# A change to a kernel

A Trainium2 kernel in raw Bass. Each change is traced through the code before it is run; then its result is given, and at the end why.

## The inputs

From the reference program:

~~~python
D_MODEL = 2048
BATCH = 1
SEQ = 256
DEPTH = 1
CHUNK = 64
Q_BLOCK = 128
HEAD_DIM = 128
D_MIX = D_MODEL
D_SB = D_MIX // 2
D_CH = D_MIX - D_SB
N_HEADS_SB = D_SB // HEAD_DIM
N_HEADS_CH = D_CH // HEAD_DIM
LEFT_CHUNKS = 8
BAND = LEFT_CHUNKS + 1
REL_CLIP = 256
N_REL = REL_CLIP + CHUNK
D_IN = 4 * D_SB + 4 * D_CH
NORM_EPS = 1e-6
NEG_BIG = -1e30
MLA_NOPE = 128
MLA_ROPE = 64
MLA_V = 128
MLA_HEADS = D_MODEL // MLA_V
MLA_Q_RANK = 768
MLA_KV_RANK = 512
MLA_QK = MLA_NOPE + MLA_ROPE
ROPE_THETA = 10000.0
SWA_HEAD_DIM = 64
SWA_HEADS = D_MODEL // SWA_HEAD_DIM
SWA_KV_HEADS = 4
SWA_GROUP = SWA_HEADS // SWA_KV_HEADS
WINDOW = 128
BLOCK = 128
REL_BUCKETS = 32
REL_MAX_DIST = 128
D_FF = 5632
CONV_WIDTH = 3
EPS = 1e-6
NEG = -1e30
MLA_IN = MLA_Q_RANK + MLA_KV_RANK + MLA_ROPE
SWA_Q = SWA_HEADS * SWA_HEAD_DIM
SWA_KV = SWA_KV_HEADS * SWA_HEAD_DIM
N_BRANCH = 2
IN_COLS = MLA_IN + SWA_Q + 2 * SWA_KV + N_BRANCH * D_MODEL
_drawn_inputs = setup_inputs
def setup_inputs(seed=0):
    out = dict(first_inputs(seed))
    for name, value in second_inputs(seed + 1).items():
        if name != "x":
            out[name + "_2"] = value
    return out
def setup_inputs(seed=0):
    import zlib
    import numpy as np
    out = dict(_drawn_inputs(seed))
    spreads = {}
    factors = {'norm_g': 6.122,
     'q_norm_g': 8.0,
     'k_norm_g': 8.0,
     'rel_bias': 8.0,
     'g_q_lat_2': 50.392,
     'g_kv_lat_2': 23.096,
     'sinks_2': 56.128,
     'conv_b_2': 200.0,
     'c_2': 3.509,
     'w_ada_2': 3.298,
     'b_ada_2': 8.0,
     'g_pre_mix_2': 8.0,
     'g_post_mix_2': 8.0,
     'w_in_2': 4.818,
     'w_uq_2': 5.144,
     'w_ukv_2': 4.839,
     'rel_bias_2': 44.38,
     'w_o_2': 4.82,
     'g_pre_ffn_2': 8.0,
     'g_post_ffn_2': 8.0,
     'w_up_2': 4.689,
     'conv_w_2': 4.679,
     'w_down_2': 4.686}
    for name, (base, spread) in spreads.items():
        noise = np.random.default_rng([zlib.crc32(name.encode()), seed]).standard_normal(out[name].shape)
        drawn = base * np.exp(spread * noise) if base else spread * noise
        out[name] = __import__('jax').numpy.asarray(drawn.astype(out[name].dtype))
    for name, factor in factors.items():
        out[name] = (out[name] * factor).astype(out[name].dtype)
    return out
~~~

## The kernel

This version passes the check below. Parts that the changes do not touch are left out, as marked.

~~~python
from contextlib import ExitStack, contextmanager
import numpy as np
import concourse.bass as bass
from concourse import mybir
F32 = mybir.dt.float32
F32R = mybir.dt.float32r
BF16 = mybir.dt.bfloat16
ALU = mybir.AluOpType
ACT = mybir.ActivationFunctionType
AX = mybir.AxisListType
ds = bass.ds
P = 128
SEQ = 256
ST = SEQ // P
D = 2048
KT = D // P
PANEL = 512
SLOTS = KT // 2
AHEAD = 3
RING = 4
EPS = 1e-6
NEG = -1e30
HD = 128
N_A = N_B = 8
CHUNK = 64
REL_CLIP = 256
N_REL = REL_CLIP + CHUNK
# ... lines 28 to 30 left out
SWA_H, SWA_G, SWA_D, WINDOW, BUCKETS = 32, 4, 64, 128, 32
BAND = 2 * WINDOW
FF = 5632
FT = FF // P
TOEP = 384
# ... lines 36 to 39 left out
SH1, SC1, GT1, SH2, SC2, GT2 = range(6)
class Tally:
    def __init__(self, eng, credits):
        self.eng, self.credits = eng, credits
# ... lines 44 to 47 left out
        if self.i is not None and key in self.stride:
# ... lines 49 to 52 left out
    def ready(self, sem, k=1):
        return self._next(("ready", sem.name), k) + self.credits.get(sem.name, 0)
    def free(self, sem, k=1):
        return self._next(("free", sem.name), k)
    def skip(self, sem, k=1, what="ready"):
        self._next((what, sem.name), k)
    @contextmanager
    def loop(self, n, **strides):
        keys = {}
        for name, k in strides.items():
            what, sem = name.split("_", 1)
            keys[(what, sem)] = k
        before = dict(self.count)
        with self.eng.Fori(0, n) as i:
            self.i, self.stride = i, keys
            yield i
            self.i = None
        for key in {*self.count, *keys}:
            moved = self.count.get(key, 0) - before.get(key, 0)
            if moved != keys.get(key, 0):
                raise ValueError(f"{key}: moved {moved}, stride {keys.get(key, 0)}")
            self.count[key] = before.get(key, 0) + n * moved
def block_kernel(nc, x, norm_g, w_in, q_norm_g, k_norm_g, rel_bias, w_out, c_2, w_ada_2, b_ada_2,
# ... lines 76 to 79 left out
    with ctx:
        def sb(name, shape, dt=F32):
            return ctx.enter_context(nc.sbuf_tensor(name, shape, dt))
        semaphores = {}
        credits = {"chunk_used": RING, "acc_free0": 1, "acc_free1": 1,
# ... lines 85 to 97 left out
        aT_hi, aT_lo = aT[:, :, 0, :], aT[:, :, 1, :]
# ... lines 99 to 104 left out
        X = rows(0, D)
        QKV_B = rows(0, 3 * N_B * HD)
        QKV_A = rows(6144, 3 * N_A * HD)
        ADA_1 = arena[:, 12288:12288 + 2 * D]
        ADA_SC2 = arena[:, 16384:16384 + D]
# ... lines 110 to 115 left out
        QS = rows(14336, SWA_H * SWA_D)
# ... lines 117 to 119 left out
        MIX = rows(4096, D)
        G_MIX = arena[:, 8192:8192 + D]
# ... lines 122 to 125 left out
        B_MIX = arena[:, 4096:4096 + D]
        ADA_GT1 = arena[:, 6144:6144 + D]
# ... lines 128 to 157 left out
        GATES = (rows(18432, PANEL), rows(12288, PANEL))
        squares = sb("squares", [P, 4 * ST])
# ... lines 160 to 162 left out
        PS = ctx.enter_context(nc.psum_tensor("PS", [P, 8, 512], F32))
        B_T, B_S0, B_S1, B_P, B_O = 2, 3, 4, 5, 7
        B_G = 6
# ... lines 166 to 176 left out
        win_dram = nc.dram_tensor("window_bias", (SWA_H, TOEP), F32, kind="Internal").ap()
# ... lines 178 to 181 left out
        acc_free = [sem("acc_free0"), sem("acc_free1")]
        gate_ready = sem("gate_ready")
        gates_used = sem("gates_used")
# ... lines 185 to 201 left out
        rows_ready = sem("rows_ready")
        rows_T = sem("rows_T")
        aT_hi_ready, aT_ready = sem("aT_hi_ready"), sem("aT_ready")
# ... lines 205 to 228 left out
        def give(eng, *names):
            for name in names:
                eng.nop().then_inc(semaphores[name], credits[name])
# ... lines 232 to 241 left out
        block = ctx.enter_context(nc.Block())
        PE_PANEL = dict(ready_lo_ready=8, free_acc_free0=1, free_acc_free1=1)
        LANDED = {f"ready_landed{r}": 16 for r in range(RING)}
        ACT_PANEL = dict(**{k: 2 * v for k, v in LANDED.items()}, free_chunk_used=8)
        DVE_PANEL = dict(ready_hi_ready=8)
# ... lines 247 to 252 stand in the diff
            return None if odd or who is None else (*who, j % 4)
        FINAL_ORDER = ((0, 0), (0, 1), (0, 2), (0, 3), (1, 0), (1, 2), (1, 1), (1, 3))
        BY_PE = ((1, 2), (1, 3))
        N_PANELS = 16 + 4 + 3 + 1 + 4 + 4 + 4 + 4
        UQ, N_UQ, N_UKV = 4 * (HD + ROPE), 4 * QT, 4 * VT
        @block.sync
        def _(sp):
            T = Tally(sp, credits)
            n_raw, n_ada, n_bias = [0], [0], [0]
            def load(src, first=False):
# ... lines 263 to 270 left out
                else:
                    dst = dst[:, 0:src.shape[1]]
                sp.dma_start(dst, src).then_inc(landed[m % RING], 16)
            def load_chunk(w, j, c0, first=False, width=PANEL):
                load(w[2 * P * j:2 * P * (j + 1), ds(c0, width)].rearrange("(k p) n -> p k n", p=P), first)
            def load_ada(row, c0):
                j = n_ada[0] % 2
# ... lines 278 to 301 stand in the diff
                sp.dma_start(X[:, :, a:b], x[0, :, a:b].rearrange("(s p) n -> p s n", p=P)).then_inc(x_landed[j], 16)
                if j < RING:
                    load_chunk(W_IN, j, C_B0, first=True)
            def g1_ada(kt0):
                def beside(i, slot):
                    if slot % 2 == 0:
                        load_ada(i * P + kt0 * P, (SH1, SC1)[slot // 4] * D + 1024 * (slot // 2 % 2))
                return beside
            def chunk_bias(h):
                b = n_bias[0] % 2
                n_bias[0] += 1
                sp.wait_ge(bias_used, T.free(bias_used))
                for q0 in (0, CHUNK):
                    first, end = 2 * P * b + CHUNK - q0, 2 * P * (b + 1)
                    src = bass.AP(rel_bias.tensor, h * N_REL, [[1, CHUNK], [1, end - first]])
                    sp.dma_start(bias[q0:q0 + CHUNK, first:end], src).then_inc(bias_landed[b], 16)
            def ada_and_bias(i, slot):
                if slot < 2:
                    chunk_bias(i * 2 + slot)
                g1_ada(6)(i, slot)
            def first_ada(slot):
                if slot in (0, 1, 3, 4):
                    load_ada(0, 1024 * (slot - slot // 3))
            panel(W_IN, C_B0, upto(W_IN, C_B0 + PANEL), first_ada)
            panels(5, W_IN, C_B0 + PANEL, upto(W_IN, 0), g1_ada(1), free_ada_done=4)
# ... lines 327 to 339 stand in the diff
            panel(W_IN2, PANEL, lambda j: load_chunk(W_IN2, j, 2 * PANEL, width=LAT - 2 * PANEL), lambda slot: sc2(1, slot))
            panel(W_IN2, 2 * PANEL, upto(W_IN2, C_KVS), lambda slot: sc2(2, slot), LAT - 2 * PANEL)
            def load_uq(j):
                load(w_uq_2[0, P * (j % QT):P * (j % QT + 1), UQ * (j // QT):UQ * (j // QT + 1)])
# ... lines 344 to 358 left out
            def load_up(j, c0):
                src = w_up_2[0, 4 * P * (j // 2):4 * P * (j // 2 + 1), ds(c0 + (j % 2) * FF, 2 * P)]
# ... lines 361 to 387 left out
            for k, (s, b) in enumerate(FINAL_ORDER):
                cols = slice(PANEL * b, PANEL * (b + 1))
# ... lines 390 to 393 left out
                sp.dma_start(out[0, s * P:(s + 1) * P, cols], X[:, s, cols]).then_inc(stored, 16)
            sp.wait_ge(stored, 16 * 4 * ST)
        @block.gpsimd
        def _(pool):
# ... lines 398 to 416 left out
            nc.gpsimd.memset(ADA_1, 0.0).then_inc(acc_zeroed, 1)
            for t, r, src, n in [(0, C_PREMIX, g_pre_mix_2, KT),
# ... lines 419 to 422 left out
                nc.gpsimd.dma_start(PARAM[r:r + n, t, :], src.rearrange("a (r n) -> (a r) n", n=P)).then_inc(par_landed, 16)
# ... lines 424 to 428 left out
            nc.gpsimd.memset(ADA_SC2, 0.0).then_inc(acc_zeroed, 1)
            pool.wait_ge(win_ready, 1)
            nc.gpsimd.dma_start(win_dram[:, 0:383], expanded).then_inc(win_stored, 16)
            def stage_sb(h):
                pool.wait_ge(sb_transposed, T.free(sb_transposed))
                nc.gpsimd.tensor_copy(stage[:, :, 0, :], QKV_A[:, :, ds(h * HD, HD)])
                nc.gpsimd.tensor_copy(stage[:, :, 1, :], QKV_A[:, :, ds(h * HD + N_A * HD, HD)])\
                    .then_inc(sb_staged, 1)
            pool.wait_ge(acc_free[1], credits["acc_free1"] + 9)
            pool.wait_ge(qk_transposed, credits["qk_transposed"] + N_B)
# ... lines 439 to 445 stand in the diff
            nc.gpsimd.memset(bias[:, 0:384], 0.0).then_inc(pool_step, 1)
            pool.wait_ge(pool_step, 15)
            select(bias[:, 0:P], ALU.is_ge, 0, 1, -1, NEG).then_inc(mask_ready, 1)
            select(bias[:, 2 * P:3 * P], ALU.is_ge, 0, 1, -1, NEG).then_inc(mask_ready, 1)
            def rope(dst, src, heads, done):
# ... lines 451 to 457 left out
                nc.gpsimd.tensor_tensor(dst[:, :, 0:w], src, cosT[:, :, 0:w], ALU.mult).then_inc(pool_step, 1)
# ... lines 459 to 467 left out
            pool.wait_ge(rows_ready, 4)
            for s in range(ST):
                nc.gpsimd.dma_start(x1_dram[s * P:(s + 1) * P, :], X[:, s, :]).then_inc(x_saved, 16)
            pool.wait_ge(rope_landed, 64)
            pool.wait_ge(acc_free[1], credits["acc_free1"] + 16 + 4 + 3)
# ... lines 473 to 482 left out
            def stage_mla(pair):
                pool.wait_ge(qk_transposed, T.free(qk_transposed))
# ... lines 485 to 490 left out
            pool.wait_ge(o_ready, credits["o_ready"] + N_B + MLA_H // 2)
            nc.gpsimd.memset(ADA_GT1, 0.0).then_inc(acc_zeroed, 1)
            def stage_swa(group, j):
                pool.wait_ge(qk_transposed, T.free(qk_transposed))
# ... lines 495 to 500 left out
            pool.wait_ge(acc_free[1], credits["acc_free1"] + 16 + 4 + 4 + 1)
            def window_bias(pair):
                b = pair % 2
                pool.wait_ge(bias_used, T.free(bias_used))
                src = bass.AP(win_dram.tensor, 2 * pair * TOEP, [[1, P], [TOEP, 2], [1, BAND]])
# ... lines 506 to 510 left out
            pool.wait_ge(s_read, credits["s_read"] + N_B + MLA_H)
# ... lines 512 to 533 left out
        def _(act):
            T = Tally(act, credits)
            n = [0]
            def split(width=PANEL):
                m = n[0]
                n[0] += 1
                act.wait_ge(landed[m % RING], T.ready(landed[m % RING], 16))
                act.wait_ge(chunk_used, T.free(chunk_used))
                nc.scalar.activation(part_of(w_hi, m, width), part_of(raw, m, width), ACT.Copy).then_inc(hi_ready, 1)
# ... lines 543 to 546 left out
            def square(src, total):
                width = src.shape[-1]
                dst = s_sb[:, :, :].rearrange("p a b -> p (a b)")[:, 0:width] if width <= Q_RANK else \
                    PS[:, B_S1:B_S1 + 2, :].rearrange("p b n -> p (b n)")[:, 0:width]
                nc.scalar.activation(dst, src, ACT.Square, accum_out=total).then_inc(act_step, 1)
                act.wait_ge(act_step, T.ready(act_step))
# ... lines 553 to 558 left out
            def columns_hi(j, dst, gain=None, shift=None, banks=B_T):
                act.wait_ge(rows_T, T.ready(rows_T))
                bank = PS[:, banks + j % 4, :]
                if gain is None:
                    last = nc.scalar.activation(dst[:, 2 * j:2 * j + 2, :], bank.rearrange("p (k t) -> p k t", k=2),
                                                ACT.Copy)
                else:
                    for k in range(2):
                        last = nc.scalar.activation(dst[:, 2 * j + k, :], bank[:, SEQ * k:SEQ * (k + 1)],
                                                    ACT.Identity, bias=shift(2 * j + k), scale=gain(2 * j + k))
                last.then_inc(aT_hi_ready, 1)
            def first_panel(*columns, out=None, **banks):
                for slot in range(SLOTS):
                    for j in COLUMNS[slot]:
                        columns_hi(j, *columns, **banks)
                    if out is not None and slot == SLOTS - 1:
                        out()
                    split()
# ... lines 577 to 645 left out
            def inv_x(s):
# ... lines 647 to 653 left out
            def gate(func, gates=GATES[1], row_scale=None):
                nc.scalar.activation(spare[:], zero_c[:], func).then_inc(act_step, 1)
                act.wait_ge(act_step, T.ready(act_step))
                act.wait_ge(gates_used, T.free(gates_used))
                for s in range(ST):
                    products(s)
                    nc.scalar.activation(gates[:, s, :], PS[:, s, :], func,
                                         scale=row_scale(s) if row_scale else 1.0).then_inc(acc_free[s], 1)
            SP_ = ACT_PANEL
# ... lines 663 to 708 left out
            GATED = dict(**SP_, ready_acc_ready=1, ready_chunk_used=8)
# ... lines 710 to 737 left out
            def panel(start=None, before=None, func=None, gates=GATES[1], ahead=0, more=0):
                for slot in range(SLOTS):
                    if slot >= ahead:
                        split()
                    if slot == SLOTS - 1 and func is not None:
                        gate(func, gates, inv_x if func == ACT.Silu else None)
                        for _ in range(more):
                            split()
# ... lines 746 to 762 stand in the diff
                    split()
                x1_squares(i + 1)
            act.nop().then_inc(var_ready, 1)
            T.skip(acc_ready, 4)
            T.skip(chunk_used, 4 * SLOTS)
# ... lines 768 to 775 left out
            for slot in range(SLOTS):
                if slot == SLOTS - 1:
                    for s in range(ST):
                        products(s)
                        nc.scalar.activation(KR[:, s, :], PS[:, s, LAT - 2 * PANEL - ROPE:LAT - 2 * PANEL], ACT.Copy)
                        nc.scalar.activation(LATR[:, s, 2 * PANEL:LAT], PS[:, s, 0:LAT - 2 * PANEL], ACT.Copy)\
                            .then_inc(acc_free[s], 1)
# ... lines 783 to 795 left out
            for g in range(4):
                for k in range(QT):
# ... lines 798 to 806 left out
                    if g == 0 and k < 4:
                        part, s = divmod(k, ST)
                        act.wait_ge(acc_free[s], 1 + 16 + 4 + 3)
# ... lines 810 to 830 left out
            panel(("mla", 0))
            with T.loop(3, **SP_, **PAIRS) as i:
                panel(("mla", i + 1), ("mla", i))
            T.skip(acc_ready, 4)
            T.skip(chunk_used, 4 * SLOTS)
            panel(("swa", 0), ("mla", 3), ACT.Sigmoid)
# ... lines 837 to 853 stand in the diff
                mix_squares(p)
                split()
            def x2_square(j):
                s, half = j // 2, j % 2
                act.wait_ge(x2_ready, j + 1)
                square(X[:, s, 1024 * half:1024 * (half + 1)], squares[:, 2 * s + half:2 * s + half + 1])
# ... lines 860 to 882 left out
            def taps(pair, b, summed=None):
                act.wait_ge(conv_sum, summed or T.ready(conv_sum))
                act.wait_ge(y_done, T.free(y_done))
# ... lines 886 to 890 left out
            def silu(b):
                act.wait_ge(conv_d, T.ready(conv_d))
                nc.scalar.activation(conv_g[b], conv_g[b], ACT.Silu).then_inc(conv_s, 1)
# ... lines 894 to 957 left out
        def _(dve):
            T = Tally(dve, credits)
            n = [0]
            def split(width=PANEL):
                m = n[0]
                n[0] += 1
                dve.wait_ge(hi_ready, T.ready(hi_ready))
                nc.vector.tensor_tensor(part_of(w_lo, m, width), part_of(raw, m, width),
                                        part_of(w_hi, m, width).bitcast(F32), ALU.subtract).then_inc(lo_ready, 1)
# ... lines 967 to 976 left out
            def gated(s, squares=False):
# ... lines 978 to 1016 left out
            def mod_sums(part, bank):
                dve.wait_ge(ada_cols, T.ready(ada_cols))
                total = tmp_b[:, 0, :]
                link(nc.vector.tensor_reduce(total, PS[:, bank:bank + 4, :].rearrange("p b (k n) -> p (b k) n", k=4),
                                             AX.X, ALU.add))
                nc.vector.tensor_tensor(mod[:, part, :], total, col[:, C_ADA + KT * part:C_ADA + KT * (part + 1)],
                                        ALU.add).then_inc(mod_ready, 1)
                T.skip(mod_ready)
# ... lines 1025 to 1043 left out
            def row_mean(s, parts):
# ... lines 1045 to 1047 left out
                nc.vector.tensor_scalar(v, v, 1.0 / D, EPS, ALU.mult, ALU.add).then_inc(std_ready, 1)
# ... lines 1049 to 1051 left out
            def diagonals(at, n=ST):
# ... lines 1053 to 1055 left out
                last.then_inc(rows_ready, 2)
            def columns_lo(j, dst, hi, gain=None, shift=None, banks=B_T):
                dve.wait_ge(aT_hi_ready, T.ready(aT_hi_ready))
                bank = PS[:, banks + j % 4, :]
                if gain is not None and shift is None:
# ... lines 1061 to 1064 left out
                    last.then_inc(aT_ready, 1)
                    T.skip(aT_ready)
                    return
                if gain is not None:
                    dve.wait_ge(aT_ready, T.ready(aT_ready, 0))
                    for k in range(2):
                        last = nc.vector.tensor_scalar(full[:, SEQ * k:SEQ * (k + 1)], bank[:, SEQ * k:SEQ * (k + 1)],
                                                       gain(2 * j + k), shift(2 * j + k), ALU.mult, ALU.add)
                    link(last)
                    bank = full
# ... lines 1075 to 1080 stand in the diff
                               [list(whole.ap[0])] + ([[BAND, heads]] if heads > 1 else []) + [[-1, n]])
            def first_panel(beside, *columns, out=None, **banks):
                for slot in range(SLOTS):
                    for j in COLUMNS[slot]:
                        columns_lo(j, *columns, **banks)
                    if out is not None and slot == SLOTS - 1:
                        out()
                    split()
                    beside(slot)
            def softmax(kind, scale, i=None, j=None):
                b = None if j is None else j % 2
                dve.wait_ge(scores_done, T.ready(scores_done))
                dve.wait_ge(p_transposed, T.free(p_transposed))
# ... lines 1094 to 1119 left out
                if kind == "swa":
                    nc.vector.scalar_tensor_tensor(
                        out=smx[:, 4:8].rearrange("p (t e) -> p t e", t=ST), in0=top, scalar=-1.0,
                        in1=minus_sink[:, :, ds(i * 8 + 2 * j, 2)], op0=ALU.mult, op1=ALU.min).then_inc(nm_full, 1)
# ... lines 1124 to 1143 left out
            def stage_b(h):
                dve.wait_ge(qk_transposed, T.free(qk_transposed))
                src = QKV_B[:, :, 0:2 * N_B * HD].rearrange("p s (k n) -> p s k n", k=2)[:, :, :, ds(h * HD, HD)]
                r = inv_b[:, :, :].rearrange("p s (k h) -> p s k h", k=2)[:, :, :, ds(h, 1)].to_broadcast([P, ST, 2, HD])
                nc.vector.tensor_tensor(stage[:], src, r, ALU.mult).then_inc(stage_full, 1)
# ... lines 1149 to 1172 left out
            def ada_piece(acc, p, slot, kt0):
                if slot % 2 == 0:
                    ada(acc, slot // 2 % 2, p * 2 + (kt0 + slot // 4))
# ... lines 1176 to 1259 left out
            for p, (start, before) in enumerate(((("sb", 0), None), (("sb", 1), ("sb", 0)), (None, ("sb", 1)),
                                                 (None, None))):
                for slot in range(SLOTS):
                    split()
                    heads(slot, start, before)
# ... lines 1265 to 1289 stand in the diff
                        add_out((i + 2) * PANEL)
                    split()
                    ada_piece(ADA_SC2, i + 2, slot, 0)
            gain(0, C_PREMIX, SC1)
            mean(0, [D], 4)
# ... lines 1295 to 1353 left out
            def panel(p, start, before, out, acc=None):
                for slot in range(SLOTS):
                    split()
                    if acc is not None:
                        ada_piece(acc, p, slot, 0)
                    elif slot == SLOTS - 1:
                        out(p)
                    heads(slot, start, before)
                if acc is not None:
                    out(p)
# ... lines 1364 to 1370 left out
            def gate_mla(p):
# ... lines 1372 to 1375 left out
                last.then_inc(gates_used, 1)
# ... lines 1377 to 1380 left out
            with T.loop(3, **OUTP, **HEADS4, ready_win_landed0=32, ready_win_landed1=32, ready_bias_used=4,
                        ready_acc_free0=1, ready_acc_free1=1, ready_dve_step=8) as i:
                panel(i + 1, ("swa", i + 1), ("swa", i), gate_mla, ADA_GT1)
            dve.wait_ge(acc_zeroed, 4)
            def gate_swa(p):
                for s in range(ST):
                    gated(s)
                    o = QS[:, s, ds(p * PANEL, PANEL)]
                    link(nc.vector.tensor_tensor(o, o, GATES[1][:, s, :], ALU.mult))
# ... lines 1390 to 1404 stand in the diff
                ada_piece(ADA_SH2[1], 0, slot, 8)
                if slot in (3, 6):
                    half = slot // 6
# ... lines 1408 to 1414 stand in the diff
            def o_out(i, rows=range(ST)):
# ... lines 1416 to 1425 stand in the diff
                    ada_piece(ADA_SH2[1], p, slot, 8)
                o_out(p)
                split()
            for slot in range(SLOTS - 2):
# ... lines 1430 to 1432 left out
            def residual(s):
                inverse_rms(s, 1)
                dve.wait_ge(acc_free[s], 1 + N_PANELS)
                for half in range(2):
                    cols = slice(1024 * half, 1024 * (half + 1))
                    nc.vector.scalar_tensor_tensor(out=X[:, s, cols], in0=MIX[:, s, cols], scalar=stat[:, 8 + s:9 + s],
                                                   in1=X[:, s, cols], op0=ALU.mult, op1=ALU.add).then_inc(x2_ready, 1)
# ... lines 1440 to 1470 left out
            def y_split(kt, slot):
                dve.wait_ge(y_hi, T.ready(y_hi))
                nc.vector.tensor_tensor(aT_lo[:, slot, :], YT[:, ds(kt, 1), :].rearrange("p a t -> p (a t)"),
                                        aT_hi[:, slot, :].bitcast(F32), ALU.subtract).then_inc(y_ready, 1)
# ... lines 1475 to 1491 left out
            first_panel(lambda slot: None, aT_lo, aT_hi, lambda k: gains[:, 1, k:k + 1], lambda k: mod[:, SH2, k:k + 1],
                        banks=B_UP1)
# ... lines 1494 to 1544 left out
            def final(s, b):
                cols = slice(PANEL * b, PANEL * (b + 1))
# ... lines 1547 to 1568 left out
        def _(pe):
# ... lines 1570 to 1578 left out
            def chunk(slot, kts, a_hi=None, a_lo=None, width=PANEL, k0=0, bank=0, wait=True):
                a_hi, a_lo = a_hi or aT_hi, a_lo or aT_lo
                m = n[0] % RING
                n[0] += 1
                pe.wait_ge(lo_ready, T.ready(lo_ready))
                wh = w_hi[:, m, :].rearrange("p (k n) -> p k n", k=2)
                wl = w_lo[:, m, :].rearrange("p (k n) -> p k n", k=2)
                for s in range(ST):
                    if slot == 0 and wait:
                        pe.wait_ge(acc_free[s], T.free(acc_free[s]))
                    for k in range(2):
                        kt = 2 * slot + k
                        mm = three(PS[:, bank + s, 0:width], a_hi[:, k0 + kt, s * P:(s + 1) * P], a_lo[:, k0 + kt, s * P:(s + 1) * P],
                                   wh[:, k, 0:width], wl[:, k, 0:width], kt == 0, kt == kts - 1)
                    if slot == kts // 2 - 1 and s == 0:
                        mm.then_inc(acc_ready, 1)
                mm.then_inc(chunk_used, 1)
            def row_by_row(slots, bank):
                at = [(n[0] + j) % RING for j in range(len(slots))]
                n[0] += len(slots)
                for s in range(ST):
                    for slot, m in zip(slots, at):
                        wh = w_hi[:, m, :].rearrange("p (k n) -> p k n", k=2)
                        wl = w_lo[:, m, :].rearrange("p (k n) -> p k n", k=2)
                        if s == 0:
                            pe.wait_ge(lo_ready, T.ready(lo_ready))
                        for k in range(2):
                            kt = 2 * slot + k
                            mm = three(PS[:, bank + s, :], aT_hi[:, kt, s * P:(s + 1) * P], aT_lo[:, kt, s * P:(s + 1) * P],
                                       wh[:, k, :], wl[:, k, :], False, kt == KT - 1)
                        if s == 1:
                            mm.then_inc(chunk_used, 1)
                        elif slot == SLOTS - 1:
                            mm.then_inc(acc_ready, 1)
            def keep_busy(n, bank):
                for _ in range(n):
                    pe.transpose(PS[:, bank, 0:P], ident[:], ident[:])
            def transpose_group(j, src, scale=None, banks=B_T):
                for k in range(2):
                    for s in range(ST):
                        dst = PS[:, banks + j % 4, SEQ * k + P * s:SEQ * k + P * (s + 1)]
                        if scale is None:
                            tr = pe.transpose(dst, src(s, 2 * j + k), ident[:])
                        else:
                            tr = pe.matmul(dst, src(s, 2 * j + k), diag[:, scale(2 * j + k) + s, :], start=True,
                                           stop=True)
                tr.then_inc(rows_T, 1)
            def first_panel(src, scale=None, banks=B_T, step=None):
                def plain(slot, columns):
                    columns(slot + 1)
                    chunk(slot, KT)
                step = step or plain
                pe.wait_ge(rows_ready, T.ready(rows_ready, 2))
                base = T.ready(aT_ready, 8) - 8
                for j in range(4):
                    transpose_group(j, src, scale, banks)
                for slot in range(SLOTS):
# ... lines 1636 to 1641 stand in the diff
                                   stop=True)
                mm.then_inc(spread_done, 1)
            def ada_transpose(acc, bank):
                for k in range(KT):
                    tr = pe.transpose(PS[:, bank + k // 4, P * (k % 4):P * (k % 4 + 1)], acc[:, P * k:P * (k + 1)],
                                      ident[:])
                tr.then_inc(ada_cols, 1)
# ... lines 1649 to 1652 left out
            def head_T(kind, j=0):
                pe.wait_ge(stage_full, T.ready(stage_full))
                pe.wait_ge(qkT_full, T.free(qkT_full))
# ... lines 1656 to 1664 left out
            def mla_S(i, j):
                if j % 2 == 0:
                    pe.wait_ge(qkT_full, T.ready(qkT_full))
                pe.wait_ge(s_read, T.free(s_read))
# ... lines 1669 to 1675 left out
            def head_S(kind):
                pe.wait_ge(qkT_full, T.ready(qkT_full))
                pe.wait_ge(s_read, T.free(s_read))
# ... lines 1679 to 1685 left out
            def head_P(kind):
                pe.wait_ge(p_done, T.ready(p_done))
                pe.wait_ge(pT_full, T.free(pT_full))
# ... lines 1689 to 1692 left out
            def head_O(kind, v, heads=1, w=HD):
                pe.wait_ge(pT_full, T.ready(pT_full))
                pe.wait_ge(o_done, T.free(o_done))
# ... lines 1696 to 1701 left out
            def sb_T():
                pe.wait_ge(sb_staged, T.ready(sb_staged))
                pe.wait_ge(sb_qkT, T.free(sb_qkT))
# ... lines 1705 to 1739 left out
            base = T.ready(aT_ready, 8) - 8
# ... lines 1741 to 1744 left out
            for slot in range(SLOTS):
                pe.wait_ge(aT_ready, base + slot + 1)
# ... lines 1747 to 1775 left out
            pe.wait_ge(o_done, credits["o_done"] + N_B)
# ... lines 1777 to 1780 left out
            def panel(start=None, before=None, columns_read=None):
                for slot in range(SLOTS):
# ... lines 1783 to 1795 left out
                        else:
                            sb_Z(h[2] % 2) if h[0] == "sb" else head_S(h[0])
                    if h := due(slot, 0, start, before):
                        if h[0] == "sb":
# ... lines 1800 to 1817 stand in the diff
            keep_busy(36, B_G)
            first_panel(lambda s, k: X[:, s, P * k:P * (k + 1)], lambda k: 0)
            for slot in range(SLOTS):
                chunk(slot, KT)
            for slot in range(SLOTS):
                chunk(slot, KT, width=LAT - 2 * PANEL)
            base = T.ready(aT_ready, 5) - 5
            for slot in range(SLOTS):
                chunk(slot, KT)
                if slot < 5:
                    if slot == 4:
                        pe.wait_ge(aT_ready, base + 1)
                    transpose_group(slot, lambda s, k: LATR[:, s, P * k:P * (k + 1)])
            pe.wait_ge(aT_ready, base + 5)
# ... lines 1832 to 1850 left out
            for g in range(4):
                for kt in range(QT):
# ... lines 1853 to 1856 left out
                    for a in range(2):
                        if first:
                            pe.wait_ge(q_out, 3 * g + a - 2) if g else pe.wait_ge(acc_free[a], T.free(acc_free[a], 0) + 1)
# ... lines 1860 to 1867 left out
                    if (g, kt) == (0, 1):
                        pe.wait_ge(kr_ready, 1)
                        pe.wait_ge(ada_done, credits["ada_done"] + 64 + 32)
# ... lines 1871 to 1899 left out
            pe.wait_ge(ada_done, credits["ada_done"] + 64 + 32 + 16)
# ... lines 1901 to 1903 left out
            panel(("mla", 0), columns_read=6)
            for i in range(3):
                panel(("mla", i + 1), ("mla", i))
            panel(("swa", 0), ("mla", 3))
# ... lines 1908 to 1932 stand in the diff
                m = n[0] % RING
                n[0] += 1
                pe.wait_ge(lo_ready, T.ready(lo_ready))
                wh = w_hi[:, m, :].rearrange("p (k n) -> p k n", k=4)
                wl = w_lo[:, m, :].rearrange("p (k n) -> p k n", k=4)
                bank = (B_UP1 if odd else 0) + 2 * (slot % 2)
# ... lines 1939 to 1945 left out
                if slot == 0:
                    T.free(conv_sum)
                    pe.wait_ge(conv_sum, T.free(conv_sum))
# ... lines 1949 to 1957 left out
            pe.wait_ge(acc_free[0], 1 + N_PANELS)
            pe.wait_ge(acc_free[1], 1 + N_PANELS)
# ... lines 1960 to 1965 left out
            for slot in range(SLOTS):
                up_chunk(slot, True)
                if slot == 4:
                    pe.wait_ge(ada_done, credits["ada_done"] + 64 + 96 + 32)
                    pe.wait_ge(conv_sum, credits["conv_sum"] + FT - 2)
                    spread(ADA_GT2, 0, range(4))
            def down(j, at, s, half, first, last, used=False):
                for c in range(2):
                    cols = slice(PANEL * c, PANEL * (c + 1))
# ... lines 1975 to 1985 left out
            for s in range(ST):
                if s == 1:
                    pe.wait_ge(conv_sum, credits["conv_sum"] + FT + 2)
# ... lines 1989 to 2056 left out
~~~

## The check

Each version is built for the chip and then run in the instruction-level simulator with its race detector on. The run must end, and the outputs must be finite and agree with the reference within bounds. A version can fail by a data race, a semaphore race, a deadlock, NaN or inf, wrong values, a read of memory that it has not written, or a refusal by the build. The simulator fills memory that was never written with NaN and refuses most reads of bytes that still belong to an earlier tile. The race detector takes semaphore waits and drains, with what follows from them, as order. Queue order serves between TensorE's matmuls and transposes, except in the row-tile case below; on another engine it does not order a compute instruction's write after an earlier compute instruction's read, whatever the distance. It also counts as data races, when nothing orders them, two engines on one PSUM bank and 32-partition quadrant, reads included; two matmuls from different row tiles of one tiling mode into one bank and quadrant; and two Pool instructions in which different Q7 cores both read or both write the same 16 partitions, the cores being counted from each operand's start partition. A wait on an engine's compute instruction covers its earlier compute instructions. Most reads of SBUF or PSUM bytes last written under another tensor's name are refused, padding included.

## Change 1, to the kernel above

~~~diff
--- before.py
+++ after.py
@@ -247,6 +247,10 @@
         START_B = (1, 3)
         X_PIECES = ((0, 256), (256, 512), (512, 1024), (1024, 1536), (1536, D))
         COLUMNS = ((0, 1), (2, 3), (4,), (5,), (6,), (7,), (), ())
+        EARLY = 6
+        LATE_COLUMNS = ((), (), (), (6,), (7,), (), (), ())
+        B_ROT = 4
+        B_SPREAD = 4
         def due(slot, after, start, before):
             j, odd = divmod(slot - after, 2)
             who = start if j >= 0 else before
@@ -278,24 +282,26 @@
                 n_ada[0] += 1
                 sp.wait_ge(ada_done, T.free(ada_done))
                 sp.dma_start(ada_raw[:, j, :], w_ada_2[0, ds(row, P), ds(c0, 1024)]).then_inc(ada_landed[j], 16)
-            def panel(w, c0, following, beside=None, width=PANEL):
+            def panel(w, c0, following, beside=None, width=PANEL, block=lambda j: j):
                 for slot in range(SLOTS):
                     if slot + RING < SLOTS:
-                        load_chunk(w, slot + RING, c0, width=width)
+                        load_chunk(w, block(slot + RING), c0, width=width)
                     else:
                         following(slot + RING - SLOTS)
                     if beside is not None:
                         beside(slot)
-            def panels(n, w, c0, following, beside=None, **strides):
+            def panels(n, w, c0, following, beside=None, block=lambda j: j, **strides):
                 strides = dict(ready_lo_ready=8, **strides)
                 if n > 1:
                     with T.loop(n - 1, **strides) as i:
-                        panel(w, i * PANEL + c0, lambda j: load_chunk(w, j, i * PANEL + (c0 + PANEL)),
-                              None if beside is None else lambda slot: beside(i, slot))
+                        panel(w, i * PANEL + c0, lambda j: load_chunk(w, block(j), i * PANEL + (c0 + PANEL)),
+                              None if beside is None else lambda slot: beside(i, slot), block=block)
                 last = c0 + PANEL * (n - 1)
-                panel(w, last, following, None if beside is None else lambda slot: beside(n - 1, slot))
-            def upto(w, c0):
-                return lambda j: load_chunk(w, j, c0)
+                panel(w, last, following, None if beside is None else lambda slot: beside(n - 1, slot), block=block)
+            def upto(w, c0, block=lambda j: j):
+                return lambda j: load_chunk(w, block(j), c0)
+            def turned(j):
+                return (j + SLOTS // 2) % SLOTS
             W_IN, W_OUT, W_IN2, W_O = w_in[0], w_out[0], w_in_2[0], w_o_2[0]
             C_B0 = 4 * N_A * HD
             for j, (a, b) in enumerate(X_PIECES):
@@ -327,13 +333,13 @@
             panels(4, W_IN, 0, upto(W_IN, 2048), ada_and_bias, free_ada_done=4, free_bias_used=2)
             panels(2, W_IN, 2048, upto(W_IN, 7168), g1_ada(10), free_ada_done=4)
             panels(2, W_IN, 7168, upto(W_IN, 3072), g1_ada(12), free_ada_done=4)
-            panels(2, W_IN, 3072, upto(W_OUT, 0), g1_ada(14), free_ada_done=4)
+            panels(2, W_IN, 3072, upto(W_OUT, 0, turned), g1_ada(14), free_ada_done=4)
             def ada_piece(part, kt0):
                 def beside(i, slot):
                     if slot % 2 == 0:
                         load_ada(i * (2 * P) + (kt0 + slot // 4) * P, part * D + 1024 * (slot // 2 % 2))
                 return beside
-            panels(4, W_OUT, 0, upto(W_IN2, 0), ada_piece(SC2, 0), free_ada_done=4)
+            panels(4, W_OUT, 0, upto(W_IN2, 0), ada_piece(SC2, 0), block=turned, free_ada_done=4)
             C_KVS = LAT + SWA_H * SWA_D
             sc2 = ada_piece(SC2, 8)
             panel(W_IN2, 0, upto(W_IN2, PANEL), lambda slot: sc2(0, slot))
@@ -439,7 +445,7 @@
             with T.loop(2, free_sb_transposed=4) as i:
                 for j in range(4):
                     stage_sb(i * 4 + j)
-            pool.wait_ge(rows_T, 8 + 8)
+            pool.wait_ge(rows_T, 8 + SLOTS // 2)
             for s in range(ST):
                 nc.gpsimd.dma_start(X[:, s, :], x[0, s * P:(s + 1) * P, :]).then_inc(x_again, 16)
             pool.wait_ge(s_read, credits["s_read"] + N_B)
@@ -746,17 +752,33 @@
                         if func == ACT.Silu:
                             nc.scalar.preload_act_table_set("natural_log_exp_and_others")
                     heads(slot, start, before)
-            for p, (start, before) in enumerate(((("sb", 0), None), (("sb", 1), ("sb", 0)), (None, ("sb", 1)),
-                                                 (None, None))):
-                panel(start, before, ACT.Silu, GATES[0], ahead=int(p > 0), more=int(p < 3))
+            def turning_panel(func, gates, ahead=0):
+                for slot in range(SLOTS):
+                    if slot >= ahead:
+                        split()
+                    if slot >= SLOTS - EARLY:
+                        columns_hi(slot - (SLOTS - EARLY), aT_hi, banks=B_ROT)
+                    if slot == SLOTS - 1:
+                        gate(func, gates, inv_x if func == ACT.Silu else None)
+                        if func == ACT.Silu:
+                            nc.scalar.preload_act_table_set("natural_log_exp_and_others")
+            def turned_panel(out):
+                for slot in range(SLOTS):
+                    if slot == SLOTS - 1 and out is not None:
+                        out()
+                    split()
+                    for j in LATE_COLUMNS[slot]:
+                        columns_hi(j, aT_hi, banks=B_ROT)
+            for p, (start, before) in enumerate(((("sb", 0), None), (("sb", 1), ("sb", 0)), (None, ("sb", 1)))):
+                panel(start, before, ACT.Silu, GATES[0], ahead=int(p > 0), more=1)
+            turning_panel(ACT.Silu, GATES[0], ahead=1)
             for s in range(ST):
                 T.skip(acc_free[s], 12)
             def x1_squares(p):
                 for s in range(ST):
                     act.wait_ge(acc_free[s], T.ready(acc_free[s]))
                     square(X[:, s, ds(p * PANEL, PANEL)], squares[:, ds(p + 4 * s, 1)])
-            first_panel(aT_hi)
-            nc.scalar.preload_act_table_set("natural_log_exp_and_others")
+            turned_panel(None)
             x1_squares(0)
             with T.loop(3, **SP_, ready_act_step=2, ready_acc_free0=1, ready_acc_free1=1) as i:
                 for slot in range(SLOTS):
@@ -837,17 +859,18 @@
             with T.loop(3, **GATED, **HEADS4, ready_act_step=1, free_gates_used=1) as i:
                 panel(("swa", i + 1), ("swa", i), ACT.Sigmoid)
             panel(None, ("swa", 3), ACT.Sigmoid)
-            with T.loop(3, **GATED, ready_act_step=1, free_gates_used=1) as i:
+            with T.loop(2, **GATED, ready_act_step=1, free_gates_used=1) as i:
                 panel(func=ACT.Sigmoid)
+            turning_panel(ACT.Sigmoid, GATES[1])
             def mix_squares(p, rows=range(ST)):
                 for s in rows:
                     products(s)
-                    square(PS[:, 2 * (p % 2) + s, :], squares[:, p + 4 * s:p + 4 * s + 1])
+                    square(PS[:, 2 * ((p + 1) % 2) + s, :], squares[:, p + 4 * s:p + 4 * s + 1])
                     act.nop().then_inc(gate_ready, 1)
             def first_squares():
                 nc.scalar.preload_act_table_set("natural_log_exp_and_others")
                 mix_squares(0)
-            first_panel(aT_hi, out=first_squares)
+            turned_panel(first_squares)
             for p in range(1, 3):
                 for slot in range(SLOTS - 1):
                     split()
@@ -1075,6 +1098,17 @@
                 nc.vector.tensor_tensor(dst[:, 2 * j:2 * j + 2, :], bank.rearrange("p (k t) -> p k t", k=2),
                                         hi[:, 2 * j:2 * j + 2, :].bitcast(F32), ALU.subtract).then_inc(aT_ready, 1)
                 T.skip(aT_ready)
+            def turning(slot):
+                if slot >= SLOTS - EARLY:
+                    columns_lo(slot - (SLOTS - EARLY), aT_lo, aT_hi, banks=B_ROT)
+            def turned_panel(beside, out):
+                for slot in range(SLOTS):
+                    if slot == SLOTS - 1:
+                        out()
+                    split()
+                    for j in LATE_COLUMNS[slot]:
+                        columns_lo(j, aT_lo, aT_hi, banks=B_ROT)
+                    beside(slot)
             def descending(at, n, heads=1):
                 whole = bias[:, :]
                 return bass.AP(whole.tensor, whole.offset + at + n - 1,
@@ -1265,25 +1299,27 @@
                     if p and slot == 0:
                         gate_out(p - 1)
                     g1(slot, p + 12)
+                    if p == 3:
+                        turning(slot)
             gate_out(3)
             dve.wait_ge(gates_used, credits["gates_used"] + 4)
             nc.vector.nop().then_inc(rows_ready, 2)
             OUTP = dict(**DP, **ADA)
             dve.wait_ge(acc_zeroed, 2)
-            def add_out(c0):
+            def add_out(c0, bank=0):
                 dve.wait_ge(x_again, 32)
                 for s in range(ST):
                     products(s)
-                    nc.vector.tensor_tensor(X[:, s, ds(c0, PANEL)], X[:, s, ds(c0, PANEL)], PS[:, s, :],
+                    nc.vector.tensor_tensor(X[:, s, ds(c0, PANEL)], X[:, s, ds(c0, PANEL)], PS[:, bank + s, :],
                                             ALU.add).then_inc(acc_free[s], 1)
-            first_panel(lambda slot: ada_piece(ADA_SC2, 0, slot, 0), aT_lo, aT_hi, out=lambda: add_out(0))
-            mod_sums(SH1, B_T)
+            turned_panel(lambda slot: ada_piece(ADA_SC2, 0, slot, 0), lambda: add_out(0, 2))
+            mod_sums(SH1, B_ROT)
             for slot in range(SLOTS):
                 if slot == SLOTS - 1:
                     add_out(PANEL)
                 split()
                 ada_piece(ADA_SC2, 1, slot, 0)
-            mod_sums(SC1, B_T)
+            mod_sums(SC1, B_ROT)
             with T.loop(2, **OUTP) as i:
                 for slot in range(SLOTS):
                     if slot == SLOTS - 1:
@@ -1390,15 +1426,18 @@
                     o = o.rearrange("p (h n) -> p h n", h=4)
                     last = nc.vector.tensor_tensor(o, o, QO(s, p), ALU.add)
                 last.then_inc(gates_used, 1)
-            def gates_panel(p, before=None):
+            def gates_panel(p, before=None, last=False):
                 for slot in range(SLOTS):
                     split()
                     ada_piece(ADA_GT1, p, slot, 8)
                     heads(slot, None, before)
+                    if last:
+                        turning(slot)
                 gate_swa(p)
             gates_panel(0, ("swa", 3))
-            with T.loop(3, **OUTP, ready_acc_free0=1, ready_acc_free1=1, ready_dve_step=2) as i:
+            with T.loop(2, **OUTP, ready_acc_free0=1, ready_acc_free1=1, ready_dve_step=2) as i:
                 gates_panel(i + 1)
+            gates_panel(3, last=True)
             dve.wait_ge(gates_used, credits["gates_used"] + 4 + 4 + 4)
             nc.vector.nop().then_inc(rows_ready, 2)
             def o_slot(slot):
@@ -1408,7 +1447,7 @@
                     cols = slice(1024 * half, 1024 * (half + 1))
                     dve.wait_ge(spread_done, half + 1)
                     dve.wait_ge(row_landed, 32)
-                    nc.vector.tensor_tensor(B_MIX[:, cols], PS[:, B_G:B_G + 2, :].rearrange("p b n -> p (b n)"),
+                    nc.vector.tensor_tensor(B_MIX[:, cols], PS[:, B_SPREAD:B_SPREAD + 2, :].rearrange("p b n -> p (b n)"),
                                             B_MIX[:, cols], ALU.add).then_inc(g_read, 1)
                     dve.wait_ge(g_read, half + 1)
                     link(nc.vector.tensor_tensor(G_MIX[:, cols], B_MIX[:, cols], G_MIX[:, cols], ALU.mult))
@@ -1416,10 +1455,10 @@
                 cols = slice(PANEL * i, PANEL * (i + 1))
                 for s in rows:
                     gated(s, squares=True)
-                    nc.vector.tensor_tensor(MIX[:, s, cols], PS[:, 2 * (i % 2) + s, :], G_MIX[:, cols],
+                    nc.vector.tensor_tensor(MIX[:, s, cols], PS[:, 2 * ((i + 1) % 2) + s, :], G_MIX[:, cols],
                                             ALU.mult).then_inc(acc_free[s], 1)
             dve.wait_ge(acc_zeroed, 5)
-            first_panel(o_slot, aT_lo, aT_hi, out=lambda: o_out(0))
+            turned_panel(o_slot, lambda: o_out(0))
             for p in range(1, 3):
                 for slot in range(SLOTS - 1):
                     split()
@@ -1636,6 +1675,22 @@
                     step(slot, lambda n: pe.wait_ge(aT_ready, base + n))
                     if slot < 4:
                         transpose_group(slot + 4, src, scale, banks)
+            def turning_panel(src, gated):
+                for slot in range(SLOTS):
+                    chunk(slot, KT)
+                    if slot == 1:
+                        pe.wait_ge(gates_used, gated)
+                    if slot in range(1, EARLY + 1):
+                        transpose_group(slot - 1, src, banks=B_ROT)
+            def turned_panel(src, step):
+                base = T.ready(aT_ready, 8) - 8
+                for slot in range(SLOTS):
+                    pe.wait_ge(aT_ready, base + slot + 1)
+                    step(slot)
+                    if slot in (2, 3):
+                        if slot == 2:
+                            pe.wait_ge(rows_ready, T.ready(rows_ready, 2))
+                        transpose_group(slot + 4, src, banks=B_ROT)
             def spread(acc, bank, parts):
                 for b, part in enumerate(parts):
                     mm = pe.matmul(PS[:, bank + b, :], ones[:], acc[:, PANEL * part:PANEL * (part + 1)], start=True,
@@ -1800,18 +1855,20 @@
                             sb_T()
                         elif h[0] == "swa" or h[2] % 2 == 0:
                             head_T(h[0], h[2])
-            for start, before in ((("sb", 0), None), (("sb", 1), ("sb", 0)), (None, ("sb", 1)), (None, None)):
+            for start, before in ((("sb", 0), None), (("sb", 1), ("sb", 0)), (None, ("sb", 1))):
                 panel(start, before)
-            keep_busy(14, B_G)
-            pe.wait_ge(acc_free[0], 1 + 16)
-            pe.wait_ge(acc_free[1], 1 + 16)
-            first_panel(lambda s, k: (QKV_A if k < 8 else QKV_B)[:, s, P * (k % 8):P * (k % 8 + 1)])
+            def gated_heads(s, k):
+                return (QKV_B if k < 8 else QKV_A)[:, s, P * (k % 8):P * (k % 8 + 1)]
+            turning_panel(gated_heads, credits["gates_used"] + 3)
+            turned_panel(gated_heads, lambda slot: chunk(slot, KT, bank=2, wait=False))
+            for s in range(ST):
+                T.skip(acc_free[s], 1, "free")
             pe.wait_ge(ada_done, credits["ada_done"] + 64)
-            ada_transpose(ADA_1[:, 0:D], B_T)
+            ada_transpose(ADA_1[:, 0:D], B_ROT)
             for slot in range(SLOTS):
                 chunk(slot, KT)
             pe.wait_ge(mod_ready, 1)
-            ada_transpose(ADA_1[:, D:2 * D], B_T)
+            ada_transpose(ADA_1[:, D:2 * D], B_ROT)
             with T.loop(2, **PE_PANEL) as i:
                 for slot in range(SLOTS):
                     chunk(slot, KT)
@@ -1908,25 +1965,26 @@
             with T.loop(3, **PE_PANEL, **HEADS4) as i:
                 panel(("swa", i + 1), ("swa", i))
             panel(None, ("swa", 3))
-            with T.loop(3, **PE_PANEL) as i:
+            with T.loop(2, **PE_PANEL) as i:
                 panel()
-            keep_busy(20, B_G)
-            def o_step(slot, columns):
-                columns(slot + 1)
-                chunk(slot, KT)
+            def gated_rows(s, k):
+                return QS[:, s, P * k:P * (k + 1)]
+            turning_panel(gated_rows, credits["gates_used"] + 4 + 4 + 3)
+            def o_step(slot):
+                chunk(slot, KT, bank=2, wait=False)
                 if slot in (2, 5):
                     if slot == 2:
                         pe.wait_ge(ada_done, credits["ada_done"] + 64 + 32 + 16 + 32)
                     else:
                         pe.wait_ge(g_read, 1)
-                    spread(ADA_GT1, B_G, (0, 1) if slot == 2 else (2, 3))
-            first_panel(lambda s, k: QS[:, s, P * k:P * (k + 1)], step=o_step)
+                    spread(ADA_GT1, B_SPREAD, (0, 1) if slot == 2 else (2, 3))
+            turned_panel(gated_rows, o_step)
             for p in range(1, 3):
                 for slot in range(SLOTS):
-                    chunk(slot, KT, bank=2 * (p % 2), wait=p > 1)
+                    chunk(slot, KT, bank=2 * ((p + 1) % 2))
             for slot in range(SLOTS - 3):
-                chunk(slot, KT, bank=2)
-            row_by_row(range(SLOTS - 3, SLOTS), 2)
+                chunk(slot, KT)
+            row_by_row(range(SLOTS - 3, SLOTS), 0)
             pe.wait_ge(ada_done, credits["ada_done"] + 64 + 96)
             ada_reduce(ADA_SH2[1])
             def up_chunk(slot, odd, columns=None):
~~~

### Trace

Step 1, the hunks.
- Constants: EARLY=6, LATE_COLUMNS, B_ROT=4 and B_SPREAD=4 (banks 4..7 and 4..5).
- SP: W_OUT chunks load in order (j+4)%8.
- Pool: X reload waits rows_T 12, not 16.
- ACT: last Silu and last Sigmoid panels become `turning_panel`; following ones become `turned_panel`; mix_squares banks swap.
- DVE: same split; add_out(0) reads banks 2,3; mod_sums reads 4..7; spread reads 4,5; o_out banks swap.
- PE: six transpose groups inside the last gate panel, two in the next panel; its chunks go to banks 2,3 with wait=False; one acc_free skip; keep_busy calls and explicit acc_free waits removed.

Step 2, K order. `following(j)` on the last W_IN panel loads blocks 4,5,6,7; W_OUT slots 4..7 load 0..3. Slot 0 therefore holds rows 1024.., and `gated_heads` gives QKV_B for k<8. Slot 4 holds rows 0.. against QKV_A k=8. The three looped panels use `block=block`, and the last panel too. Its following is the unturned `upto(W_IN2, 0)`. W_O keeps natural order with `gated_rows`. Products match.

Step 3, are the sources gated when transposed? Groups 0..5 cover k=0..11. Gate panels run 7168 (B, two panels), then 3072 (A, two). gate_out(0..2) covers k 0..11, and PE waits `gates_used` credits+3 before group 0. gate_out(3) writes k 12..15, read by groups 6,7 after rows_ready. Second site: gate_swa(0..2) covers QS columns 0..1535, k 0..11; the wait is credits+4+4+3. Both counts agree.

Step 4, does writing aT early destroy the running panel's operand? Group j is issued after chunk(j+1); columns_hi(j) writes tiles 2j,2j+1 after rows_T. Chunk j read those tiles and precedes on PE, where the Trainium skill says matmuls start and complete in order. Groups 6,7 come in the next panel, after the old chunks 6,7. Closed.

Step 5, bank reuse. Group 4 reuses bank 4 at PE slot 5 with no aT_ready wait. Is columns_lo(0) finished? DVE does it in slot 2. chunk(5) waits the lo_ready of its split, issued by DVE at slot 5, or at slot 4 if the splits run one ahead. Either is later than slot 2. columns_lo(0) itself waited for aT_hi_ready, covering ACT. Group 5 at slot 6 needs columns_lo(1), slot 3, before the split of slot 5 at the earliest. Groups 6 and 7 follow aT_ready base+3 and base+4, exactly columns 2 and 3.

Step 6, banks 4..7 against the last heads. `("sb", 1)` finishes in p=2. Group 0 follows gates_used 3, from DVE gate_out(2) in p=3, after all DVE head work of p=2. ACT's `heads` call in slot 7 of p=2 comes after its `more` split. If ACT splits exactly on slot, chunk(1)'s split comes later than that call; if splits run one ahead, it does not. Whether ACT still reads a bank there, and which, is in left-out lines. This remains the thinnest ordering of the first site. At the second site two whole panels separate the swa heads from the transposes.

Step 7, deadlock of the rotation. DVE slot s needs group s-2, issued at PE slot s-1, whose lo chunk is already split. ACT splits before columns_hi in each slot, and DVE splits before columns_lo. In turned panels group 6 is issued at PE slot 2 and taken at slot 3; group 7 at 3 and taken at 4. PE needs base+7 at slot 6 and base+8 at slot 7. No cycle. `out()` before the slot-7 split looks circular, but the removed first_panel calls placed it likewise; a split already ahead would have to come from left-out lines, and the new order keeps the same split positions.

Step 8, acc_free. Panel 17 now uses banks 2,3 without waiting while ACT may read banks 0,1 for gate 3: distinct banks. The old consumption is replaced by `T.skip(..., "free")`, so panel 18 waits 18, which is add_out(0). That wait covers banks 0,1 as well. At the O site, p=0 takes none; p=1 waits for the last gate (banks 0,1), p=2 for o_out(0) (banks 2,3), p=3 for o_out(1) (banks 0,1). The old sequence also consumed three. Readers use 2*((p+1)%2): 2,0,2,0, equal to the writers; row_by_row uses 0. The DVE increment of panel 17 follows gate_out(3), which consumes ACT's gates, so increment order is held by that dependency.

Step 9, Pool reload. rows_T 12 means groups 0..3 of the second set: all of QKV_B. X occupies arena 0..4095; QKV_B 0..6143; QKV_A begins at 6144. Remaining transposes read only QKV_A. gate_out(0,1) writes precede by gates_used then rows_T. Closed.

Step 10, ada and spread banks. ada_transpose into 4..7 follows aT_ready base+8. The second waits mod_ready 1. keep_busy(36, B_G) now overlaps mod_sums(SC1) bank 6, but two later panels' lo_ready were issued after that read. Spread into 4,5 at slot 2 could collide with columns_lo(4),(5); DVE did these in the previous panel, and chunk(2) waits a split issued in the turned panel. The second spread waits g_read 1. x2_square writes 4,5 only after x2_ready, behind DVE's reads.

Step 11, final O panel now in 0,1, then `ada_reduce(ADA_SH2[1])`. Its bank is left out. Even up chunks in bank 0 need new columns after rows_ready, behind the residual that waits on 1+N_PANELS.

Step 12, the removed preload: turning_panel already preloads the set after Silu; Copy and Square follow. New loops drop from 3 to 2 on ACT, DVE and PE alike, each followed by one explicit panel.

Step 13, weighing. No printed fault is found. The riskiest new access is the unguarded reuse of bank 4 by group 4, closed by `pe.wait_ge(lo_ready, T.ready(lo_ready))` in chunk(5). Left-out ACT head reads and ada_reduce's bank leave some doubt. The forecast is that the version passes; a PSUM data race would be the next most likely result.

Verdict before the run: it passes the check (chance of passing: 76 in 100).

### Result

The version failed with a data race.

~~~text
PsumBankConflict: PSUM bank conflict (core 0): PE WRITE(PS) and the earlier Activation READ(PS) both use PSUM bank 4, partitions 0-31, and nothing orders them: the earlier instruction is Activation instruction #323 and engine PE is only synchronized with Activation instructions through #322.
Prior Instruction I-2816 : ACT Activation wait:S[rows_T]>=9 out=[dt.float32r@aT_set:[[8192, 128], [512, 2], [1, 256]]] in=[dt.float32@PS_set+2048:[[4096, 128], [1, 512]], 0, 1, 0] func=ActivationFunctionType.Copy  update:S[aT_hi_ready]++1
Current Instruction I-9121 :  PE Matmult out=[dt.float32@PS_set+2048:[[4096, 128], [1, 128]]] in=[dt.float32@ident_set:[[128, 128], [1, 128]], dt.float32@arena_set+6144:[[19584, 128], [1, 128]]] start_tensor_calc=True stop_tensor_calc=True is_transpose=True tile_size=(128, 128) tile_position=(0, 0) 
~~~

## Trying a fix

PE's transpose reads arena+6144, `gated_heads` k=8, so it is group 4 writing bank 4. Activation #323 is `columns_hi(0)`, which waits rows_T>=9 and reads that bank; PE has seen only #322, likely the split before it. With AHEAD=3, chunk(5) is likely split at slot 2, ahead of `columns_hi(0)` and `columns_lo(0)`, so its lo_ready covers neither. `transpose_group(slot - 1, src, banks=B_ROT)` thus reuses banks 4 and 5 unguarded. The repair must wait for aT_ready base+1 and base+2, which cover both readers. The same slip stands in `o_step`: `spread` writes banks 4 and 5 at slot 2, where base+3 and chunk(2)'s split do not cover `columns_lo(5)`; it needs base+6. Waits on PE serve both sites and keep the rotation.

~~~diff
--- before.py
+++ after.py
@@ -1677,4 +1677,5 @@
                         transpose_group(slot + 4, src, scale, banks)
             def turning_panel(src, gated):
+                base = T.ready(aT_ready, 0)
                 for slot in range(SLOTS):
                     chunk(slot, KT)
@@ -1682,4 +1683,6 @@
                         pe.wait_ge(gates_used, gated)
                     if slot in range(1, EARLY + 1):
+                        if slot > 4:
+                            pe.wait_ge(aT_ready, base + slot - 4)
                         transpose_group(slot - 1, src, banks=B_ROT)
             def turned_panel(src, step):
@@ -1975,4 +1978,5 @@
                 if slot in (2, 5):
                     if slot == 2:
+                        pe.wait_ge(aT_ready, T.ready(aT_ready, 0) - 2)
                         pe.wait_ge(ada_done, credits["ada_done"] + 64 + 32 + 16 + 32)
                     else:
~~~

Each aT_ready increment follows `columns_lo`, which waited for `columns_hi`, so both readers of banks 4 and 5 precede the new writes. No cycle appears: group 0 is issued at PE slot 1 and group 1 at slot 2, well before the waits at slots 5 and 6, and group 5 precedes the wait for base+6. Step size 0 leaves the tally unchanged. The remaining risk is a hidden fault, such as the left-out bank of `ada_reduce` beside the swapped O banks. Chance of passing: 77 in 100.

The patched version passed the check.

The run confirms that waiting for `aT_ready` closes the reported conflict, and the check reports no other fault; the patched version was not run on a chip. It cures the fault and keeps the rotation, giving up only PE's freedom to run ahead of the column readers. The `base + 2` wait and the hunk in `o_step` were not tested alone. The lead of three splits still rests partly on left-out lines.

## Why change 1 failed

The deciding rule is in the check: two engines on one PSUM bank and quadrant need an order, reads included. Before the change, `columns(slot + 1)` waited on `aT_ready` ahead of `transpose_group(slot + 4, ...)`, and the spread used `B_G`. The Trainium skill's PSUM page says such overlap raises PSUM_COLLISION and that colliding readers mostly get wrong data, so a chip is exposed too.

The trace in hindsight. Step 5 reached the right access and closed it wrongly. It said the split for `chunk(5)` comes "at slot 5, or at slot 4 if the splits run one ahead", without fixing the lead. Its closing for group 5 is false in the same way: with a lead of three, the split for `chunk(6)` is issued in slot 3, ahead of `turning(3)`, so it does not cover `columns_lo(1)`.

Step 7 met the evidence: `out()` stands before the slot-7 `split()` and waits for the panel's products. With aligned splits, PE's chunk 7 would need the split behind that wait, a deadlock, yet this order passed before. So splits must run ahead, and `AHEAD = 3` with `RING = 4` gives the likely distance.

Step 10 is false as well where it orders the first spread by the split for `chunk(2)`. With that lead, this split is issued in slot 7 of the panel before, ahead of `turning(7)`. The `rows_ready` wait comes too late to help, after `step(slot)`. The patched version waits there for six columns; whether the check would have failed without that wait was not run.

The "exactly on slot" case in step 6 does not occur, though what the step derives from it is sound. Its claim that the ACT heads were the thinnest ordering of the first site is false, since the reuse of bank 4 had no ordering at all. Step 13 did rank the right access as riskiest, but it repeated step 5's false closing by the `lo_ready` wait in `chunk(5)`.

To carry over. When a change drops a direct wait on a PSUM bank's readers and leans on a prefetched operand's semaphore, first work out how many slots ahead that operand is prepared, then check that its increment is ordered after every such read, directly or through other waits. Where it is not, something else, such as another wait, must order the reads before the new write, or the write must go to another bank or quadrant.
